# A change to a kernel

A Trainium2 kernel in raw Bass. Each change is traced through the code before it is run; then its result is given, and at the end why.

## The inputs

From the reference program:

~~~python
D_MODEL = 2048
BATCH = 1
SEQ = 256
DEPTH = 2
HEAD_DIM = 128
N_SLOTS = D_MODEL // HEAD_DIM
N_EVEN = (DEPTH + 1) // 2
N_ODD = DEPTH // 2
NSA_HEADS = 8
NSA_GROUPS = 2
NSA_HPG = NSA_HEADS // NSA_GROUPS
CMP_BLOCK = 32
CMP_STRIDE = 16
CMP_HIDDEN = 256
SEL_BLOCK = 64
SEL_TOP_N = 16
WINDOW = 512
MLA_HEADS = 8
MLA_Q_RANK = 512
MLA_KV_RANK = 256
MLA_NOPE = 128
MLA_ROPE = 64
MLA_V = 128
DSA_HEADS = 16
DSA_KV_HEADS = 4
IDX_HEADS = 16
IDX_DIM = 64
IDX_ROPE = 32
DSA_TOPK_MAX = 256
REL_BUCKETS = 32
REL_MAX_DIST = 128
FFN_HIDDEN = 4096
CONV_WIDTH = 3
ROPE_THETA = 10000.0
EPS = 1e-6
Q_BLOCK = 128
NEG = -1e30
FORCE = 1e9
EVEN_COLS = NSA_HEADS * HEAD_DIM + 6 * NSA_GROUPS * HEAD_DIM + 3 * NSA_HEADS + MLA_Q_RANK + MLA_KV_RANK + MLA_ROPE
EVEN_OUT = NSA_HEADS * HEAD_DIM + MLA_HEADS * MLA_V
ODD_COLS = DSA_HEADS * HEAD_DIM + 2 * DSA_KV_HEADS * HEAD_DIM + IDX_HEADS * IDX_DIM + IDX_DIM + IDX_HEADS
ODD_OUT = DSA_HEADS * HEAD_DIM
~~~

The reference program's inputs, by name, type and shape:

~~~text
x: float32 [1, 256, 2048]
c: float32 [1, 2048]
rel_bias: float32 [32, 16]
ada_w: float32 [2, 2, 2048, 6144]
ada_b: float32 [2, 2, 6144]
norm_g: float32 [2, 2, 2048]
ev_w_in: float32 [1, 2048, 3416]
ev_w_out: float32 [1, 2048, 2048]
nsa_qk_g: float32 [1, 2, 128]
cmp_pe: float32 [1, 2, 32, 128]
cmp_w1: float32 [1, 2, 4096, 256]
cmp_b1: float32 [1, 2, 256]
cmp_w2: float32 [1, 2, 256, 128]
cmp_b2: float32 [1, 2, 128]
mla_q_norm_g: float32 [1, 512]
mla_kv_norm_g: float32 [1, 256]
mla_w_uq: float32 [1, 512, 1536]
mla_w_ukv: float32 [1, 256, 2048]
mla_nope_g: float32 [1, 2, 128]
mla_rope_g: float32 [1, 2, 64]
od_w_in: float32 [1, 2048, 4176]
od_w_out: float32 [1, 2048, 2048]
dsa_qk_g: float32 [1, 2, 128]
ffn_w_up: float32 [2, 2048, 8192]
ffn_conv_w: float32 [2, 3, 8192]
ffn_conv_b: float32 [2, 8192]
ffn_w_down: float32 [2, 4096, 2048]
~~~

## The kernel

This version passes the check below. Parts that the changes do not touch are left out, as marked.

~~~python
import math
from contextlib import ExitStack, contextmanager
import numpy as np
import concourse.bass as bass
from concourse import mybir
F32 = mybir.dt.float32
F32R = mybir.dt.float32r
ALU = mybir.AluOpType
ACT = mybir.ActivationFunctionType
AX_X = mybir.AxisListType.X
P = 128
D = 2048
S = 256
ST = S // P
KT = D // P
HD = 128
NSA_H, NSA_G, MLA_H, DSA_H, DSA_KV = 8, 2, 8, 16, 4
Q_RANK, KV_RANK, ROPE = 512, 256, 64
# ... lines 19 to 21 left out
CMP_BLOCK, CMP_STRIDE, CMP_HID = 32, 16, 256
NCMP = S // CMP_STRIDE - 1
# ... lines 24 to 45 left out
EARLY_GATE = 8
# ... lines 47 to 49 left out
ROWS = {}
# ... lines 51 to 53 left out
    ROWS[_name] = (_at, _n)
# ... lines 55 to 59 left out
PRM = CB_COL + 2 * 2 * FT
C_ID, C_CAUSAL = 0, P
# ... lines 62 to 68 left out
C_COLS = C_FLIP + P
# ... lines 70 to 72 left out
def constants():
    t = np.arange(S)
    con = np.zeros((P, C_COLS), np.float32)
# ... lines 76 to 107 left out
        self.handle, self.n = handle, 0
class Lane:
    def __init__(self, eng):
        self.eng, self.last = eng, None
    def done(self, ins, sig):
        ins.then_inc(sig.handle, 1)
        sig.n = sig.n + 1
        self.last = (sig, sig.n)
    def after(self):
        if self.last is not None:
            self.eng.wait_ge(self.last[0].handle, self.last[1])
# ... lines 119 to 130 left out
        self.last = (tail, tail.n)
# ... lines 132 to 141 left out
def even_middle():
    mla = [("mla", b, j) for b in range(3) for j in range(Q_RANK // P)] + [("mla", b, j) for b in range(3, 7) for j in range(2)]
    late = mla[-6:]
    mla, mix = mla[:-6], []
# ... lines 146 to 150 left out
def trunk_program(nc, x, c, rel_bias, ada_w, ada_b, norm_g, ev_w_in, ev_w_out, nsa_qk_g, cmp_pe, cmp_w1, cmp_b1,
# ... lines 152 to 164 left out
    with ctx:
# ... lines 166 to 172 left out
        with nc.sbuf_tensor("hT", [P, KT, S], F32) as hT:
# ... lines 174 to 182 left out
        con = sb("con", [P, C_COLS])
        prm = sb("prm", [P, PRM])
# ... lines 185 to 203 left out
        wide, side, kT, kpT, qT, knT, qpT, L, PT = layout(
# ... lines 205 to 221 left out
        ps = ctx.enter_context(nc.psum_tensor("ps", [P, 8, 512], F32))
# ... lines 223 to 229 left out
        KVF = MLA_H * 2 * HD
        QF = MLA_H * (HD + ROPE)
        kvf = side[:, 0:ST * KVF].rearrange("p (t n) -> p t n", t=ST)
# ... lines 233 to 242 left out
        kc = wide[0:NCMP, tail + 768:tail + 1024]
        vc = wide[0:NCMP, tail + 1024:tail + 1280]
        hid = wide[:, tail + 1280:tail + 1400].rearrange("p (a k r) -> p a k r", a=2, k=2)
        kcT = wide[:, tail + 1400:tail + 1400 + NSA_G * NCMP]
# ... lines 247 to 267 left out
        mean_q, mean_k = (st[:, 0:48].rearrange("p (t n) -> p t n", t=ST)[:, :, c0:c1] for c0, c1 in ((0, 16), (16, 24)))
# ... lines 269 to 314 left out
        MOD_REST = ([(2, k) for k in range(KT)] + [(t, k) for k in range(KT) for t in (0, 1)],
# ... lines 316 to 333 left out
            return acc[:, 2, j * NB:(j + 1) * NB]
        CMP_REST = 0
        def unit_in_step(n_sub, m):
# ... lines 337 to 343 stand in the diff
            for kind, h in units:
                key = (kind == "mla", h)
                if key != last:
                    n, last = n + 1, key
                res.append(n)
            return res
        class Att:
            def __init__(self, tag, units):
# ... lines 352 to 364 left out
                self.kt = [h + (NSA_H if kind == "mla" else 0) for kind, h in (units[n] for n in self.first_of)]
        EVA, ODA = Att("ev", EV_UNITS), Att("od", OD_UNITS)
        LAG = 3
        S_B, T_B, O_B, Q_B = 4, 5, 6, 7
        def q_cols(att, n):
# ... lines 370 to 372 left out
            if kind == "mla":
# ... lines 374 to 475 left out
        def _(pool):
# ... lines 477 to 501 left out
            for n in range(4):
# ... lines 503 to 523 left out
                if n % 2 == 0:
# ... lines 525 to 527 left out
                    att, rest = (EVA, ODA)[n // 2], rest[ahead:]
                    for m in range(len(att.units)):
# ... lines 530 to 532 left out
                        for t, off, nk in ((1, 0, S), (0, S, P)):
                            if att.units[m][0] == "cmp":
                                off, nk = t * NCMP, NCMP
                            l = L[:, m % 4, off:off + nk]
                            ins = nc.gpsimd.tensor_scalar(l, l, rw[:, m % 3, t:t + 1], None, ALU.mult)
# ... lines 538 to 544 stand in the diff
                    return
                q = qh[n]
                kind, h = units[n]
                if q >= 1:
                    pe.wait_ge(att.q_ok.handle, q)
                rotated = sum(1 for u in units[:n] if u[0] == "mla")
                if rotated:
                    pe.wait_ge(att.r_ok.handle, rotated)
# ... lines 553 to 558 stand in the diff
                    ins = nc.tensor.transpose(ps[:, Q_B, t * P:(t + 1) * P], col, ident)
                lane.done(ins, att.q_raw)
            def rotary(n):
                if n >= len(units) or units[n][0] != "mla":
# ... lines 563 to 568 left out
                lane.done(ins, att.r_raw)
            def logits(n):
# ... lines 571 to 573 left out
                if kind == "mla":
# ... lines 575 to 578 left out
                if kind == "cmp":
                    g = h // (NSA_H // NSA_G)
                    for t in range(ST):
                        ins = nc.tensor.matmul(ps[:, b, t * P:t * P + NCMP], qs[:, t * P:(t + 1) * P],
                                               kcT[:, g * NCMP:(g + 1) * NCMP], start=True, stop=True)
                else:
                    for t, off, nk in ((1, 0, S), (0, S, P)):
                        parts = []
                        if kind == "mla":
# ... lines 588 to 600 left out
            def output(n):
# ... lines 602 to 607 left out
                if kind == "cmp":
                    for t in range(ST):
                        ins = nc.tensor.transpose(ps[0:NCMP, b, t * P:(t + 1) * P], p[:, t * NCMP:(t + 1) * NCMP], ident)
# ... lines 611 to 614 left out
                lane.done(ins, att.t_ok)
            def values(n):
                kind, h = units[n]
                q = qh[n]
                first, last = n in att.first_of, n in att.last_of
                if first and q >= 1:
# ... lines 621 to 626 left out
                if kind == "cmp":
                    ins = nc.tensor.matmul(o, vc[:, g * HD:(g + 1) * HD], PT[0:NCMP, n % 2, 0:S], start=first, stop=last)
                else:
                    v = {"slc": lambda t: ev[:, t, kv_col(3, g):kv_col(3, g) + HD],
                         "win": lambda t: ev[:, t, kv_col(5, g):kv_col(5, g) + HD],
                         "mla": lambda t: kvf[:, t, h * 2 * HD + HD:(h + 1) * 2 * HD],
                         "dsa": lambda t: od[:, t, O_V + g * HD:O_V + (g + 1) * HD]}[kind]
                    late = ps[:, O_B, P:S]
                    if first:
                        nc.tensor.matmul(late, v(1), PT[:, n % 2, 2 * P:3 * P], start=True, stop=False)
                        nc.tensor.matmul(late, v(0), PT[:, n % 2, P:S], start=False, stop=True)
                        ins = nc.tensor.matmul(ps[:, O_B, 0:P], v(0), PT[:, n % 2, 0:P], start=True, stop=True)
                    else:
                        nc.tensor.matmul(late, v(1), PT[:, n % 2, 2 * P:3 * P], start=False, stop=False)
                        ins = nc.tensor.matmul(o, v(0), PT[:, n % 2, 0:S], start=False, stop=last)
                lane.done(ins, att.o_ok)
# ... lines 643 to 648 stand in the diff
                    output(n - LAG)
                rotary(n + 1)
                for q, b in products_at(att, n):
                    pe.wait_ge(att.o_lo.handle, q + 1)
                    product(q, b)
# ... lines 654 to 657 left out
        def _(pe):
# ... lines 659 to 663 left out
            for r, (n, at) in enumerate(((ROWS_A, 0), (2 * CMP_BLOCK, PE_COL), (P, CW_COL), (P, CW_COL + P),
                                         (P, CW_COL + 2 * P), (P, CB_COL))):
                ins = nc.tensor.transpose(ps[:, r // 4, (r % 4) * P:(r % 4) * P + n], rows[0:n, r, :], con[0:n, C_ID:C_ID + n])
            lane.done(ins, prm_T)
            ins = nc.tensor.matmul(ps[0:SLOTS, 2, 0:REV], tbl[:, :], hotr, start=True, stop=True)
            lane.done(ins, rev_mm)
            for t in range(ST):
                for j in range(NCMP):
                    d0 = FWD0 + t * P - CMP_STRIDE * j - (CMP_BLOCK - 1)
                    ins = nc.tensor.matmul(ps[:, 3, (t * NCMP + j) * NSA_H:(t * NCMP + j + 1) * NSA_H],
                                           hotf[:, d0:d0 + P], tbl[:, 0:NSA_H], start=True, stop=True)
            lane.done(ins, cb_mm)
# ... lines 676 to 719 left out
            def rows_block(name, first, units, n, bank, left, extra=0, pairs_before=None, part=None):
                for u in range(*(part or (0, units))):
# ... lines 722 to 726 left out
                    for k in range(UK):
                        start, stop = u == 0 and k == 0, u == units - 1 and k == UK - 1
                        pe.wait_ge(hi_ok.handle, extra * UK + nth(name, first + u, k))
# ... lines 730 to 734 left out
                        pe.wait_ge(lo_ok.handle, extra * UK + nth(name, first + u, k))
                        for t in range(ST):
                            ins = nc.tensor.matmul(ps[:, bank + t, 0:n], left[0](u * UK + k, t), w_lo[:, k, :], start=False, stop=stop)
                    lane.done(ins, unit_used)
            def gate_rows(n, js=range(4)):
# ... lines 740 to 743 left out
                lane.done(ins, gate_red)
            def warm(products, bank):
                for _ in range(products):
                    nc.tensor.matmul(ps[:, bank, :], ones[:, :], con[:, 0:NB], start=True, stop=True)
            def keep_warm(n):
                bank = 3 if n % 2 == 0 else 1
                pe.wait_ge(res_out.handle, 4 * n + (2 if n % 2 == 0 else 3))
                warm(6, bank)
            def head_product(name, att, left):
                def product(q, b):
                    kt, at, start, stop = att.kt[q], 2 * q + b, q == 0, q == KT - 1
                    w_hi, w_lo = (x[:, (PLAN[name] + at) % RING, :] for x in (ring_hi, ring_lo))
                    pe.wait_ge(hi_ok.handle, nth(name, at, 0))
                    for t in range(ST):
                        hi, lo = (x(kt, t) for x in left)
                        nc.tensor.matmul(ps[:, 2 * b + t, :], hi, w_hi, start=start, stop=False)
                        nc.tensor.matmul(ps[:, 2 * b + t, :], lo, w_hi, start=False, stop=False)
                    pe.wait_ge(lo_ok.handle, nth(name, at, 0))
                    for t in range(ST):
# ... lines 763 to 771 stand in the diff
                gate_rows(n, range(2, 4))
                rows_block(name, 2 * KT, KT, NB, 4, left, part=(6, KT))
                pe.wait_ge(gate_ok.handle, 4 * n + 4)
                pe.wait_ge(res_out.handle, 4 * n + 1)
                rows_block(name, 3 * KT, KT, NB, 0, left, part=(0, 7))
                column_sums(n + 1)
                rows_block(name, 3 * KT, KT, NB, 0, left, part=(7, 12))
                column_turn(n + 1)
                rows_block(name, 3 * KT, KT, NB, 0, left, part=(12, KT))
# ... lines 781 to 863 left out
            def even_mixer():
# ... lines 865 to 876 left out
                def mix(units):
                    for kind, a, u in units:
# ... lines 879 to 885 left out
                        if kind == "mla" and a >= 2 and u == 0:
                            pe.wait_ge(mla_out.handle, a - 1)
                        wait_unit(g)
                        if kind == "cmp":
# ... lines 890 to 895 left out
                        else:
                            w = ring[:, g % RING, :].rearrange("p (k n) -> p k n", k=UK)
                            first, tiles = (0, Q_RANK // P) if a < 3 else (12, KV_RANK // P)
                            for k in range(UK):
                                kt = u * UK + k
                                for t in range(ST):
                                    left = (cqT if a < 3 else hT)[:, first + kt, t * P:(t + 1) * P]
                                    ins = nc.tensor.matmul(ps[:, 2 * (a % 2) + t, :], left, w[:, k, :],
                                                           start=kt == 0, stop=kt == tiles - 1)
                        lane.done(ins, unit_used)
# ... lines 906 to 910 left out
                for a in range(2):
                    for g in range(NSA_G):
                        o = ps[0:NCMP, 4 + a, g * HD:(g + 1) * HD]
                        for hc in range(2):
                            nc.tensor.matmul(o, hid[:, a, hc, g * NCMP:(g + 1) * NCMP], w2[:, a, hc, :], start=hc == 0, stop=False)
# ... lines 916 to 929 stand in the diff
            def odd_in():
                def pair_T(p):
# ... lines 932 to 935 left out
                    lane.done(ins, iq_T)
                def index_logits(hh):
# ... lines 938 to 942 left out
                    lane.done(ins, idx_mm)
                def beside(i):
                    if i == 59:
# ... lines 946 to 948 left out
                        lane.done(ins, ik_T)
# ... lines 950 to 1000 left out
        def _(act):
            lane = Lane(act)
            def run(sig_, out_, in_, f, chain=False, **kw):
                if chain:
                    lane.after()
                ins = nc.scalar.activation(out_, in_, f, **kw)
                if sig_ is not None:
                    lane.done(ins, sig_)
            def x_squares(b, scratch=sgate, half=None):
                for t in range(ST):
# ... lines 1011 to 1014 left out
                    run(xsq, scratch[:, 0:2, :].rearrange("p b s -> p (b s)"), x_sb[:, t, b * NB:(b + 1) * NB], ACT.Square, chain=True,
                        scale=D ** -0.5, accum_out=xst[:, b, t:t + 1])
# ... lines 1017 to 1091 left out
            def down(name, n, next_name):
                units = FT
                for u in range(units // 2):
                    act.wait_ge(up_pair.handle, 32 * (n // 2) + turns_for(u))
                    run(h_hi, act_hi[:, 2 * u:2 * u + 2, :], act_pair(u), ACT.Copy)
# ... lines 1097 to 1102 left out
                if n < 3:
                    run(None, root[:, :], ones[:, 0:1], ACT.Sqrt)
# ... lines 1105 to 1113 left out
                    else:
                        highs(name, (b + 1) * units + AHEAD + 10, min((b + 2) * units + AHEAD + 10, 4 * units))
                if next_name is not None:
# ... lines 1117 to 1123 stand in the diff
                        return
                    q = qh[n]
                    kind, h = units[n]
# ... lines 1127 to 1129 left out
                    if kind == "mla":
                        run(None, knT[:, :], ps[:, Q_B, S:2 * S], ACT.Copy, scale=prm[:, ROWS["nope_g"][0] + 1:ROWS["nope_g"][0] + 2])
                    g = {"dsa": 1, "mla": 2}.get(kind, 0)
                    run(att.q_ok, qT[:, q % 2, :], ps[:, Q_B, 0:S], ACT.Copy, scale=gs[:, g:g + 1])
                def rotary(n):
                    if n < len(units) and units[n][0] == "mla":
                        act.wait_ge(att.r_raw.handle, units[n][1] + 1)
                        run(att.r_ok, qpT[:, :], ps[0:ROPE, Q_B, 0:S], ACT.Copy, scale=(HD + ROPE) ** -0.5)
                def exps(n):
                    kind, h = units[n]
                    act.wait_ge(att.l_ok.handle, n + 1)
                    for t, off, nk in ((1, 0, S), (0, S, P)):
                        if kind == "cmp":
                            off, nk = t * NCMP, NCMP
                        run(att.p_ok if t == 0 else None, L[:, n % 4, off:off + nk], L[:, n % 4, off:off + nk], ACT.Exp, scale=-1.0,
                            bias=nmx[:, n % 3, t:t + 1], accum_out=sm[:, n % 3, t:t + 1])
                def probs(n):
# ... lines 1147 to 1150 left out
                    if kind == "cmp":
                        run(att.pt_ok, PT[0:NCMP, n % 2, 0:S], ps[0:NCMP, T_B, 0:S], ACT.Copy)
                    else:
                        run(att.pt_ok, PT[:, n % 2, :], ps[:, T_B, 0:3 * P], ACT.Copy)
                def rounded(n):
                    q = head_at(att, n, LAG + 2)
                    if q is not None:
                        act.wait_ge(att.o_ok.handle, n - LAG - 1)
                        raw = hT[:, att.kt[q], :]
                        run(att.o_out, raw, ps[:, O_B, 0:S], ACT.Copy)
# ... lines 1161 to 1166 stand in the diff
                        probs(n - LAG)
                    rotary(n + 1)
                    q = head_at(att, n, SPLIT_AT)
# ... lines 1170 to 1173 left out
            def even_in():
                def blk(j):
                    c0, n = EV_BLOCKS[j]
                    act.wait_ge(unit_used.handle, PLAN["ev_in"] + KT * (j + 1))
                    for t in range(ST):
                        run(proj_out if t == 1 else None, ev[:, t, c0:c0 + n], ps[:, 2 * (j % 2) + t, 0:n], ACT.Copy)
                def head_squares(c0, heads, col):
                    for t in range(ST):
                        lane.after()
                        for h in range(heads):
                            run(ev_sq, side[:, 3584 + h * HD:3584 + (h + 1) * HD], ev[:, t, c0 + h * HD:c0 + (h + 1) * HD], ACT.Square,
                                scale=HD ** -0.5, accum_out=st[:, col + heads * t + h:col + heads * t + h + 1])
                def roots(chain):
                    c0, c1 = EV_MEANS[chain]
                    act.wait_ge(ev_var.handle, chain + 1)
                    run(ev_sq, st[:, c0:c1], st[:, c0:c1], ACT.Sqrt)
                for i in range(AHEAD, len(EV_BLOCKS) * KT):
# ... lines 1191 to 1205 left out
                    if i == 110:
                        for b in range(2):
                            latent(3 + b, cqT[:, 2 * b:2 * b + 2, :], 4 + b, ROWS["qn_g"][0] + 2 * b)
                blk(len(EV_BLOCKS) - 1)
            def latent(turned, dst, bank, col):
                act.wait_ge(ek_T.handle, turned)
                for k in range(2):
                    run(ek_ok, dst[:, k, :], ps[:, bank, k * S:(k + 1) * S], ACT.Copy, scale=prm[:, col + k:col + k + 1])
            def even_mixer():
                latent(5, hT[:, 12:14, :], 5, ROWS["kvn_g"][0])
                act.wait_ge(ek_T.handle, 6)
                for b in range(2):
                    run(ek_ok, kT[:, 2 * b:2 * b + 2, :], ps[:, 6 + b, :].rearrange("p (k s) -> p k s", k=2), ACT.Copy,
                        scale=prm[:, ROWS["nsa_g"][0] + 1:ROWS["nsa_g"][0] + 2])
                run(ek_ok, kpT[:, :], ps[0:ROPE, 3, 0:S], ACT.Copy)
                for t in range(ST):
                    lane.after()
                    for h in range(4):
                        run(ev_sq, side[:, 3584 + h * HD:3584 + (h + 1) * HD], ev[:, t, NB + h * HD:NB + (h + 1) * HD], ACT.Square,
                            scale=HD ** -0.5, accum_out=st[:, 24 + 4 * t + h:25 + 4 * t + h])
                act.wait_ge(ev_var.handle, 4)
                run(ev_sq, st[:, 24:32], st[:, 24:32], ACT.Sqrt)
                run(gates_raw, ev[:, :, E_GATE:E_GATE + 3 * NSA_H], ev[:, :, E_GATE:E_GATE + 3 * NSA_H], ACT.Sigmoid)
                def hidden(a):
                    act.wait_ge(fold_mm.handle, a + 1)
                    for hc in range(2):
                        col = ROWS["b1"][0] + 2 * a + hc
                        run(hid_ok, hid[:, a, hc, :], ps[:, 7, (2 * a + hc) * 32:(2 * a + hc) * 32 + NSA_G * NCMP], ACT.Gelu_apprx_tanh,
                            bias=prm[:, col:col + 1])
# ... lines 1235 to 1245 stand in the diff
                        for h in heads:
                            q0, k0 = h * (HD + ROPE), h * 2 * HD
                            for j, src, wd in (((0, qf[:, t, q0:q0 + HD], HD), (1, qf[:, t, q0 + HD:q0 + HD + ROPE], ROPE)) if b < 3
                                               else ((2, kvf[:, t, k0:k0 + HD], HD),)):
                                run(mla_sq, msq[:, n % 6, 0:wd], src, ACT.Square, chain=n % 6 == 0, scale=wd ** -0.5,
                                    accum_out=st[:, 24 * t + 8 * j + h:24 * t + 8 * j + h + 1])
                                n += 1
                act.wait_ge(ev_nrm.handle, 16)
                for kind, a, u in MIX:
                    if (kind, u) == ("cmp", 15):
                        if a == 1:
# ... lines 1257 to 1280 stand in the diff
                    act.wait_ge(unit_used.handle, PLAN["od_in"] + KT * (j + 1))
                    for t in range(ST):
                        run(proj_out if t == 1 else None, od[:, t, c0:c0 + n], ps[:, 2 * (j % 2) + t, 0:n], ACT.Copy)
                    if j in OD_NORMED:
                        lane.after()
                        for t in range(ST):
                            for h in range(4):
                                col = 8 * OD_NORMED.index(j) + 4 * t + h
                                run(od_sq, squared[:, 4 * t + h, :], od[:, t, c0 + h * HD:c0 + (h + 1) * HD], ACT.Square,
                                    scale=HD ** -0.5, accum_out=st[:, col:col + 1])
                def roots(j):
                    jj = OD_NORMED.index(j)
                    act.wait_ge(od_var.handle, jj + 1)
                    run(od_sq, st[:, 8 * jj:8 * jj + 8], st[:, 8 * jj:8 * jj + 8], ACT.Sqrt)
                def query_pair(p):
# ... lines 1296 to 1298 left out
                    run(iq_ok, iqT[:, p % 2, :], ps[:, 4 + p % 2, 0:S], ACT.Copy)
# ... lines 1300 to 1304 left out
                for i in range(AHEAD, len(OD_BLOCKS) * KT):
                    high("od_in", i, w=UK * OD_BLOCKS[i // KT][1])
                    if i == 30:
                        run(ident_ok, ident_r[:, :], ident, ACT.Copy)
# ... lines 1309 to 1322 left out
                    if i == 118:
                        act.wait_ge(dk_T.handle, 1)
                        for j in range(DSA_KV):
                            run(dk_ok, dsa_kT[:, :, j * HD:(j + 1) * HD],
                                ps[:, 4 + j // 2, (j % 2) * S:(j % 2 + 1) * S].rearrange("p (t s) -> p t s", t=ST), ACT.Copy,
                                scale=prm[:, ROWS["dsa_g"][0] + 1:ROWS["dsa_g"][0] + 2])
                run(None, root[:, :], ones[:, 0:1], ACT.Exp)
                blk(len(OD_BLOCKS) - 1)
            def up_tile(f, before, r, s, extra=0):
# ... lines 1332 to 1334 left out
                for gv in range(2):
                    run(up_conv if gv == 1 else None, cbuf[:, b, gv, :],
                        ps[:, 4 * s + 2 * gv + q // 2, (q % 2) * S:(q % 2 + 1) * S], ACT.Identity,
                        bias=cw_now[:, s, 3, gv, q:q + 1], scale=cw_now[:, s, 2, gv, q:q + 1])
                act.wait_ge(gconv.handle, extra + (32 * f + before + 1))
                run(up_silu, sgate[:, b, :], cbuf[:, b, 0, :], ACT.Silu)
            def up(name, f):
                def one_pass(i):
                    for s in range(2):
                        first = isinstance(i, int) and s == 0
                        for u in range(2 * KT):
                            if not (first and u < AHEAD):
                                high(name, 2 * KT * s + u, i * (4 * KT))
                            if not first and u % 8 == 5:
# ... lines 1349 to 1359 left out
            for n in range(4):
                normed(n)
                if n == 0:
                    even_in()
                    even_mixer()
# ... lines 1365 to 1371 stand in the diff
                    down(f"down{n // 2}", n, "od_in" if n == 1 else None)
        @block.vector
        def _(dve):
            lane = Lane(dve)
            v = nc.vector
            def put(ins, sig_=None):
                lane.done(ins, sig_ if sig_ is not None else dve_s)
            dve.wait_ge(prm_T.handle, 1)
            for a, b in ((0, ROWS_A), (PE_COL, PE_COL + 2 * CMP_BLOCK), (CW_COL, 4 * P), (4 * P, PRM)):
                put(v.tensor_copy(prm[:, a:b], ps[:, a // 512, a % 512:a % 512 + b - a]), prm_ok)
            dve.wait_ge(rev_mm.handle, 1)
            put(v.tensor_tensor(rev, ps[0:SLOTS, 2, 0:REV], negrow, ALU.add), rev_ok)
            lane.after()
            for j, (name, sc) in enumerate((("nsa_g", HD ** -0.5), ("dsa_g", HD ** -0.5), ("nope_g", (HD + ROPE) ** -0.5))):
                put(v.tensor_scalar(gs[:, j:j + 1], prm[:, ROWS[name][0]:ROWS[name][0] + 1], sc, None, ALU.mult))
            dve.wait_ge(cs_ok.handle, 1)
            def mod_unit(m, t, col, extra=0):
                slot, landed_, before = mod_slot(m)
                dve.wait_ge(landed_, extra * (4 if m < FIRST_MOD else 8) + 16 * (before + 1))
                lane.after()
# ... lines 1392 to 1395 left out
            def first_sums():
                sums_cleared(-1)
                def one_pass(i):
                    lane.after()
# ... lines 1400 to 1463 left out
            def columns(n):
                dve.wait_ge(cols_done.handle, n + 1)
                shift, scale = (ps[:, sums_bank(n) + t, :].rearrange("p (b g r) -> p g b r", b=4, g=4)[:, :, :, 0] for t in range(2))
# ... lines 1467 to 1501 left out
            def heads_out(name, n, next_name):
                late = len(MOD_REST[n]) - rest_at[n]
# ... lines 1504 to 1521 left out
            def down(name, n, next_name):
# ... lines 1523 to 1532 left out
                late = len(MOD_REST[n]) - rest_at[n] + (EARLY_GATE if n == 1 else 0)
                def more(u0, u1):
                    for u in range(u0, u1):
                        low(name, u)
                        if u < 4 * units - 4 and due(u - units, 3 * units - 4, late):
# ... lines 1538 to 1555 left out
            def rotate(x1, x2, cos, sin, tmp, sig_):
                a, b, c_, d_ = tmp
                lane.after()
# ... lines 1559 to 1561 left out
                put(v.tensor_tensor(d_, x2, cos, ALU.mult))
                lane.after()
                put(v.tensor_tensor(x1, a, b, ALU.subtract))
# ... lines 1565 to 1571 stand in the diff
                    dve.wait_ge(att.s_ok.handle, n + 1)
                    if n >= 4:
                        dve.wait_ge(att.t_ok.handle, n - 3)
                    lane.after()
                    src = ps[:, S_B, :]
                    l = L[:, n % 4, :]
                    for t, off, nk in ((1, 0, S), (0, S, P)):
                        if kind == "cmp":
                            i0, o, b = src[:, t * P:t * P + NCMP], l[:, t * NCMP:(t + 1) * NCMP], cbias[:, t, :, h]
                        else:
                            i0, o = src[:, off:off + nk], l[:, off:off + nk]
                            b0 = 0 if t == 1 else P
                            b = causal[:, b0:S] if kind == "mla" else bias[:, h, b0:S]
                        put(v.tensor_tensor_reduce(o, i0, b, -1.0, -TAKEN, ALU.add, ALU.min, nmx[:, n % 3, t:t + 1]),
                            att.l_ok if t == 0 else None)
                def weights(n):
                    kind, h = units[n]
                    dve.wait_ge(att.p_ok.handle, n + 1)
                    lane.after()
                    gated = kind in ("cmp", "slc", "win")
                    put(v.reciprocal(rw[:, n % 3, :], sm[:, n % 3, :]), None if gated else att.w_ok)
                    if gated:
                        lane.after()
                        col = E_GATE + 3 * h + ("cmp", "slc", "win").index(kind)
                        put(v.tensor_tensor(rw[:, n % 3, :], rw[:, n % 3, :], ev[:, :, col], ALU.mult), att.w_ok)
                def remainder(n):
                    q = head_at(att, n, LAG + 2)
                    if q is not None:
                        dve.wait_ge(att.o_hi.handle, q + 1)
                        put(v.tensor_tensor(hT_lo[:, att.kt[q], :].rearrange("p (t s) -> p t s", t=ST),
# ... lines 1602 to 1607 stand in the diff
                        logits(n)
                    remainder(n)
                    q = head_at(att, n, SPLIT_AT + 1)
                    if q is not None:
                        lows(name, 2 * q, 2 * q + 2)
                    if unit_in_step(n_sub, n):
                        rest_unit(n_sub)
            def even_in():
                H2 = ROPE // 2
                def flat_keys():
                    dve.wait_ge(ek_T.handle, 1)
                    for a in range(2):
                        for g in range(NSA_G):
                            for hh in range(2):
                                src = ps[:, 6 + a, g * S + 16 * hh:g * S + 16 * hh + 240].rearrange("p (j l) -> p j l", l=16)
                                dst = flat[:, a, 16 * hh:16 * hh + 16, g * NCMP:(g + 1) * NCMP].rearrange("p l j -> p j l")
                                pe_ = prm[:, PE_COL + a * 32 + 16 * hh:PE_COL + a * 32 + 16 * hh + 16]
                                put(v.tensor_tensor(dst, src, pe_.unsqueeze(1).broadcast_to([P, NCMP, 16]), ALU.add), flat_ok)
                    for a in range(2):
                        put(v.tensor_copy(flat[:, a, :, 30:32], con[:, C_COS64:C_SIN64].rearrange("p (l r) -> p l r", r=2)), flat_ok)
# ... lines 1628 to 1631 left out
                def inverse(chain):
                    c0, c1 = EV_MEANS[chain]
                    dve.wait_ge(ev_sq.handle, (9, 16, 25, 34)[chain])
                    put(v.reciprocal(st[:, c0:c1], st[:, c0:c1]))
                    lane.after()
# ... lines 1637 to 1676 left out
            def even_mixer():
# ... lines 1678 to 1683 left out
                dve.wait_ge(mla_sq.handle, 32)
                put(v.tensor_scalar(mean_q, mean_q, EPS, None, ALU.add), mla_var)
                dve.wait_ge(mla_sq.handle, 32 + 1)
                put(v.reciprocal(mean_q, mean_q))
                lane.after()
                for t in range(ST):
                    q3 = qf[:, t, :].rearrange("p (h d) -> p h d", h=MLA_H)
                    scale_heads(q3[:, :, 0:HD], mean_q[:, t, 0:8], MLA_H, mla_nrm)
                    scale_heads(q3[:, :, HD:HD + ROPE], mean_q[:, t, 8:16], MLA_H, mla_nrm)
                    lane.after()
                    put(v.tensor_tensor(q3[:, :, HD:HD + ROPE], q3[:, :, HD:HD + ROPE],
                                        ropeg[:, 0:ROPE].unsqueeze(1).broadcast_to([P, MLA_H, ROPE]), ALU.mult), mla_nrm)
                    cos, sin = (con[:, c0 + t * H2:c0 + (t + 1) * H2].unsqueeze(1).broadcast_to([P, MLA_H, H2])
                                for c0 in (C_COS64, C_SIN64))
                    tmp = [L[:, :, :].rearrange("p b s -> p (b s)")[:, j * 256:(j + 1) * 256].rearrange("p (h d) -> p h d", h=MLA_H)
                           for j in range(4)]
                    rotate(q3[:, :, HD:HD + H2], q3[:, :, HD + H2:HD + ROPE], cos, sin, tmp, mla_nrm)
                dve.wait_ge(kc_sq.handle, 2)
                put(v.tensor_scalar(st[0:NCMP, 60:62], st[0:NCMP, 60:62], EPS, None, ALU.add), kc_var)
                put(v.tensor_copy(vc[:, :], ps[0:NCMP, 5, 0:NSA_G * HD]), vc_ok)
                dve.wait_ge(kc_sq.handle, 3)
                put(v.reciprocal(st[0:NCMP, 60:62], st[0:NCMP, 60:62]))
                lane.after()
                for g in range(NSA_G):
                    put(v.tensor_scalar(kc[:, g * HD:(g + 1) * HD], ps[0:NCMP, 4, g * HD:(g + 1) * HD], st[0:NCMP, 60 + g:61 + g],
# ... lines 1709 to 1721 stand in the diff
                    iq3 = od[:, t, O_IQ:O_IK].rearrange("p (h d) -> p h d", h=IDX_H)[:, h0:h0 + 8, :]
                    cos, sin = (con[:, c0 + t * Hf:c0 + (t + 1) * Hf].unsqueeze(1).broadcast_to([P, 8, Hf]) for c0 in (C_COS32, C_SIN32))
                    tmp = [side[:, 3088 + j * 128:3088 + (j + 1) * 128].rearrange("p (h d) -> p h d", h=8) for j in range(4)]
                    rotate(iq3[:, :, 0:Hf], iq3[:, :, Hf:2 * Hf], cos, sin, tmp, None)
                def rope_key(t):
                    cos, sin = (con[:, c0 + t * Hf:c0 + (t + 1) * Hf] for c0 in (C_COS32, C_SIN32))
                    ik = od[:, t, O_IK:O_IW]
                    rotate(ik[:, 0:Hf], ik[:, Hf:2 * Hf], cos, sin, [side[:, 3600 + j * Hf:3600 + (j + 1) * Hf] for j in range(4)], None)
                def key_and_weights():
                    lane.after()
# ... lines 1732 to 1734 left out
                def head_sum(hh):
                    dve.wait_ge(irel.handle, hh + 1)
                    lane.after()
# ... lines 1738 to 1746 left out
                def mask_sums():
                    lane.after()
# ... lines 1749 to 1818 left out
            def up(name, f):
# ... lines 1820 to 1826 left out
                def one_pass(i):
                    loop_cs(n, i)
                    j = 0
                    for s in range(2):
                        first = isinstance(i, int) and s == 0
                        put(v.tensor_copy(cw_now[:, s, 0:3, :, :], cw4[:, :, :, four(i, 8, 4 * s)]), cw_ok)
                        put(v.tensor_copy(cw_now[:, s, 3, :, :], cb3[:, :, four(i, 8, 4 * s)]), cw_ok)
                        for u in range(2 * KT):
                            if not (first and u < AHEAD):
                                low(name, 2 * KT * s + u, i * (4 * KT))
                            if not first and u % 8 == 5:
# ... lines 1838 to 1849 left out
            for n in range(4):
# ... lines 1851 to 1853 left out
                if n == 0:
                    even_in()
                    even_mixer()
# ... lines 1857 to 1863 stand in the diff
                    down(f"down{n // 2}", n, "od_in" if n == 1 else None)
INPUTS = ["x", "c", "rel_bias", "ada_w", "ada_b", "norm_g", "ev_w_in", "ev_w_out", "nsa_qk_g", "cmp_pe", "cmp_w1", "cmp_b1",
          "cmp_w2", "cmp_b2", "mla_q_norm_g", "mla_kv_norm_g", "mla_w_uq", "mla_w_ukv", "mla_nope_g", "mla_rope_g",
# ... lines 1867 to 1877 left out
~~~

## The check

Each version is built for the chip and then run in the instruction-level simulator with its race detector on. The run must end, and the outputs must be finite and agree with the reference within bounds. A version can fail by a data race, a semaphore race, a deadlock, NaN or inf, wrong values, a read of memory that it has not written, or a refusal by the build. The simulator fills memory that was never written with NaN and refuses most reads of bytes that still belong to an earlier tile.

## Change 1, to the kernel above

~~~diff
--- before.py
+++ after.py
@@ -337,7 +337,7 @@
             return m % 2 == 1 or m in (8, 16, 24) if n_sub == 0 else m % 4 != 3
         EV_UNITS = []
         for h in range(NSA_H):
-            EV_UNITS += [("cmp", h), ("slc", h), ("win", h), ("mla", h)]
+            EV_UNITS += [("slc", h), ("win", h), ("cmp", h), ("mla", h)]
         OD_UNITS = [("dsa", h) for h in range(DSA_H)]
         def qheads(units):
             n, res, last = -1, [], None
@@ -538,7 +538,7 @@
                         lane.done(ins, att.scaled)
                 for args in rest:
                     load(*args)
-        def pe_attention(pe, lane, att, product):
+        def pe_attention(pe, lane, att, product, in_front):
             units, qh = att.units, att.qh
             def queries(n):
                 if n >= len(units) or n not in att.first_of:
@@ -553,6 +553,8 @@
                 if kind == "dsa":
                     pe.wait_ge(od_nrm.handle, 4 + 2 * (h // 4))
                 if kind == "mla":
+                    if h == 0:
+                        pe.wait_ge(mla_nrm.handle, 10)
                     for t in range(ST):
                         nc.tensor.transpose(ps[:, Q_B, S + t * P:S + (t + 1) * P], kvf[:, t, h * 2 * HD:h * 2 * HD + HD], ident)
                 for t, col in enumerate(q_cols(att, n)):
@@ -643,6 +645,8 @@
             queries(0)
             queries(1)
             for n in range(len(units) + PRODUCT_AT):
+                if n in in_front:
+                    in_front[n]()
                 if n < len(units):
                     logits(n)
                 if 0 <= n - LAG < len(units):
@@ -763,9 +767,16 @@
                         ins = nc.tensor.matmul(ps[:, 2 * b + t, :], left[0](kt, t), w_lo, start=False, stop=stop)
                     lane.done(ins, unit_used)
                 return product
+            def turn_compressed():
+                pe.wait_ge(kc_ok.handle, 2)
+                for g in range(NSA_G):
+                    ins = nc.tensor.transpose(ps[:, 6, g * NCMP:(g + 1) * NCMP], kc[:, g * HD:(g + 1) * HD], con[0:NCMP, C_ID:C_ID + NCMP])
+                lane.done(ins, kc_T)
+                pe.wait_ge(kcT_ok.handle, 1)
+                pe.wait_ge(vc_ok.handle, 1)
             def heads_out(name, n, att):
                 left = parts_of_heads(att)
-                pe_attention(pe, lane, att, head_product(name, att, left))
+                pe_attention(pe, lane, att, head_product(name, att, left), {2: turn_compressed} if n == 0 else {})
                 gate_rows(n, range(0, 2))
                 rows_block(name, 2 * KT, KT, NB, 4, left, part=(0, 6))
                 pe.wait_ge(gate_ok.handle, 4 * n + 2)
@@ -916,14 +927,6 @@
                         ins = nc.tensor.matmul(o, ones[0:1, 0:NCMP], b2[0:1, a * HD:(a + 1) * HD], start=False, stop=True)
                 lane.done(ins, kc_T)
                 mix(MIX_LATE[4:])
-                pe.wait_ge(kc_ok.handle, 2)
-                for g in range(NSA_G):
-                    ins = nc.tensor.transpose(ps[:, 6, g * NCMP:(g + 1) * NCMP], kc[:, g * HD:(g + 1) * HD], con[0:NCMP, C_ID:C_ID + NCMP])
-                lane.done(ins, kc_T)
-                warm(5, 7)
-                pe.wait_ge(kcT_ok.handle, 1)
-                pe.wait_ge(vc_ok.handle, 1)
-                pe.wait_ge(mla_nrm.handle, 10)
                 pe.wait_ge(gates_ok.handle, 1)
                 pe.wait_ge(ev_nrm.handle, 16)
                 heads_out("ev_out", 0, EVA)
@@ -1117,7 +1120,7 @@
                     highs(next_name, 0, 4)
             def squares(sig_, col, src, width):
                 run(sig_, scr[:, 0:width], src, ACT.Square, chain=True, scale=width ** -0.5, accum_out=st[:, col:col + 1])
-            def attention(att, name):
+            def attention(att, name, in_front):
                 units, qh = att.units, att.qh
                 def queries(n):
                     if n >= len(units) or n not in att.first_of:
@@ -1161,6 +1164,8 @@
                         run(att.o_hi, head_both(att, q), raw.rearrange("p (t s) -> p t s", t=ST), ACT.Copy, chain=True)
                 queries(0)
                 for n in range(len(units) + LAG + 2):
+                    if n in in_front:
+                        in_front[n]()
                     rounded(n)
                     queries(n + 1)
                     if 0 <= n - LAG < len(units):
@@ -1235,11 +1240,12 @@
                 def quarter(a):
                     act.wait_ge(unit_used.handle, mix_end("cmp", a, 15))
                     run(quarter_ok, quarters[:, a, :], ps[:, 4 + a, 0:CMP_HID], ACT.Copy)
-                def mla_block(b):
+                def mla_evict(b):
                     act.wait_ge(unit_used.handle, mix_end("mla", b, 3 if b < 3 else 1))
                     for t in range(ST):
                         d = qf[:, t, b * NB:(b + 1) * NB] if b < 3 else kvf[:, t, (b - 3) * NB:(b - 2) * NB]
                         run(mla_out if t == 1 else None, d, ps[:, 2 * (b % 2) + t, :], ACT.Copy)
+                def mla_squares(b):
                     heads = {0: (0, 1), 1: (2, 3, 4), 2: (5, 6, 7)}.get(b, (2 * (b - 3), 2 * (b - 3) + 1))
                     n = 0
                     for t in range(ST):
@@ -1257,24 +1263,30 @@
                             hidden(0)
                         quarter(a)
                     elif kind == "mla" and u == (3 if a < 3 else 1):
-                        mla_block(a)
+                        mla_evict(a)
+                        mla_squares(a)
                         if a == 2:
                             act.wait_ge(mla_var.handle, 1)
                             run(mla_sq, mean_q, mean_q, ACT.Sqrt)
+                mla_evict(4)
                 hidden(1)
+                mla_squares(4)
                 act.wait_ge(kc_T.handle, 1)
                 for g in range(NSA_G):
                     run(kc_sq, scr[0:NCMP, g * HD:(g + 1) * HD], ps[0:NCMP, 4, g * HD:(g + 1) * HD], ACT.Square, scale=HD ** -0.5,
                         accum_out=st[0:NCMP, 60 + g:61 + g])
                 act.wait_ge(kc_var.handle, 1)
                 run(kc_sq, st[0:NCMP, 60:62], st[0:NCMP, 60:62], ACT.Sqrt)
-                for b in (4, 5, 6):
-                    mla_block(b)
-                act.wait_ge(mla_var.handle, 2)
-                run(mla_sq, mean_k, mean_k, ACT.Sqrt)
-                act.wait_ge(kc_T.handle, 2)
-                run(kcT_ok, kcT, ps[:, 6, 0:NSA_G * NCMP], ACT.Copy, scale=prm[:, ROWS["nsa_g"][0] + 1:ROWS["nsa_g"][0] + 2])
-                attention(EVA, "ev_out")
+                for b in (5, 6):
+                    mla_evict(b)
+                    mla_squares(b)
+                def key_roots():
+                    act.wait_ge(mla_var.handle, 2)
+                    run(mla_sq, mean_k, mean_k, ACT.Sqrt)
+                def compressed():
+                    act.wait_ge(kc_T.handle, 2)
+                    run(kcT_ok, kcT, ps[:, 6, 0:NSA_G * NCMP], ACT.Copy, scale=prm[:, ROWS["nsa_g"][0] + 1:ROWS["nsa_g"][0] + 2])
+                attention(EVA, "ev_out", {0: key_roots, 2: compressed})
             def odd_in():
                 def blk(j):
                     c0, n = OD_BLOCKS[j]
@@ -1365,7 +1377,7 @@
                     heads_out("ev_out", n, "up0")
                 elif n == 2:
                     odd_in()
-                    attention(ODA, "od_out")
+                    attention(ODA, "od_out", {})
                     heads_out("od_out", n, "up1")
                 else:
                     up(f"up{n // 2}", n // 2)
@@ -1565,7 +1577,7 @@
                 put(v.tensor_tensor(x2, c_, d_, ALU.add), sig_)
             def scale_heads(x3, r, heads, sig_):
                 put(v.tensor_tensor(x3, x3, r.unsqueeze(2).broadcast_to([P, heads, x3.shape[2]]), ALU.mult), sig_)
-            def attention(att, name, n_sub):
+            def attention(att, name, n_sub, in_front):
                 units, qh = att.units, att.qh
                 def logits(n):
                     kind, h = units[n]
@@ -1602,6 +1614,8 @@
                                             hT[:, att.kt[q], :].rearrange("p (t s) -> p t s", t=ST),
                                             head_both(att, q).bitcast(F32), ALU.subtract), att.o_lo)
                 for n in range(len(units) + LAG + 3):
+                    if n in in_front:
+                        in_front[n]()
                     if 0 <= n - 1 < len(units):
                         weights(n - 1)
                     if n < len(units):
@@ -1709,13 +1723,14 @@
                                         None, ALU.mult), kc_ok)
                 dve.wait_ge(mla_sq.handle, 32 + 16 + 1)
                 put(v.tensor_scalar(mean_k, mean_k, EPS, None, ALU.add), mla_var)
-                dve.wait_ge(mla_sq.handle, 32 + 16 + 2)
-                put(v.reciprocal(mean_k, mean_k))
-                lane.after()
-                for t in range(ST):
-                    scale_heads(kvf[:, t, :].rearrange("p (h d) -> p h d", h=MLA_H)[:, :, 0:HD], mean_k[:, t, :], MLA_H, mla_nrm)
+                def scale_mla_keys():
+                    dve.wait_ge(mla_sq.handle, 32 + 16 + 2)
+                    put(v.reciprocal(mean_k, mean_k))
+                    lane.after()
+                    for t in range(ST):
+                        scale_heads(kvf[:, t, :].rearrange("p (h d) -> p h d", h=MLA_H)[:, :, 0:HD], mean_k[:, t, :], MLA_H, mla_nrm)
                 dve.wait_ge(bias_ok.handle, 8)
-                attention(EVA, "ev_out", 0)
+                attention(EVA, "ev_out", 0, {1: scale_mla_keys})
             def odd_in():
                 Hf = IDX_ROPE // 2
                 def rope_heads(t, h0):
@@ -1857,7 +1872,7 @@
                     heads_out("ev_out", n, "up0")
                 elif n == 2:
                     odd_in()
-                    attention(ODA, "od_out", 2)
+                    attention(ODA, "od_out", 2, {})
                     heads_out("od_out", n, "up1")
                 else:
                     up(f"up{n // 2}", n // 2)
~~~

### Trace

1. Hunks in order.
- EV_UNITS: per head, cmp,slc,win,mla becomes slc,win,cmp,mla. This touches the L slots m%4, PT slots n%2, and the accumulation in bank O_B=6.
- PE attention: gains `in_front`; `queries` for mla head 0 gains a wait for mla_nrm 10.
- `turn_compressed`: the kc transposes into bank 6, with waits kc_ok 2, kcT_ok 1 and vc_ok 1, now run in front of step 2. The old block before `heads_out` goes, with `warm(5, 7)` and the mla_nrm wait.
- ACT: `mla_block` is split into evict and squares; block 4's eviction moves before `hidden(1)` and its squares after it. Key roots go in front of step 0 and the kcT copy in front of step 2.
- DVE: `scale_mla_keys` (reciprocal and scale of kvf) goes in front of step 1.
- Odd calls pass `{}`.

2. Semaphore counts for mla_sq. Query blocks 0, 1, 2 give 2 tiles × 2 × (2,3,3) heads = 8+12+12 = 32. The mean_q Sqrt gives 33. Key blocks 3 to 6 give 4 each, total 49 = 32+16+1, which is DVE's wait before the mean_k EPS add. `key_roots` gives 50 = 32+16+2. The split does not change the order of blocks, so the values stand.

3. Does the early `mla_evict(4)` deadlock? `late = mla[-6:]` holds blocks 4, 5, 6, two units each. ACT now needs block 4's two units before `hidden(1)` supplies its hid_ok. PE runs `mix(MIX_LATE[4:])` after the hid matmuls, so entries 0 to 3, which include block 4, come earlier. Whether they stand before the wait on hid_ok is in lines 906 to 910, left out. Block 4 itself needs mla_out 3, which blocks 0 to 2 supply. No cycle is shown.

4. Squares of block 4 write msq and st columns 18, 19, 42 and 43 (24t+16+h). The kc squares write scr and st 60:62. The st columns are disjoint. The placement of msq and scr is left out; kc starting at tail+768 = 6*128 fits an msq in front of it, but no overlap is shown either way.

5. Key chain across engines. DVE puts mla_var 2 before `attention`. ACT does `queries(0)`, then `key_roots` waits for mla_var 2 and gives mla_sq 50. DVE step 0 needs s_ok 1, which PE logits(0) gives from qT, after ACT's q_ok 1. DVE step 1 then runs `scale_mla_keys`. mla_nrm: per t two query scalings, one ropeg multiply and one signalled result of `rotate` = 4, so 8 for two tiles, plus 2 key scalings = 10. PE waits for 10 in the queries of unit 3 (h==0), before its kvf and qf transposes. DVE's progress to step 1 needs only PE logits(0), which precedes that wait in any in-loop placement. No cycle there.

6. Compressed chain. PE step 2: kc_ok 2 is given by DVE before attention. Transposes go to `ps[:, 6, 0:30]`, kc_T becomes 2, ACT step 2 copies kcT, and kcT_ok lets PE go on to logits(2), now the first cmp unit (index 2). Does bank 6 hold an attention output at that time? `output(n - LAG)` starts at n=3 and values need PT from it, so the first write of O_B comes after step 2, and the kcT_ok wait orders ACT's read before it. ACT at step 2 reaches `compressed` having needed only the logits of units 0 and 1. This closes. vc_ok is also waited for before values(2).

7. Other index users. DVE logits, exps and Pool scaling pick `kind` from units[n]; the gate column uses the index of the kind, not the position. `key = (kind == "mla", h)` keeps slc, win and cmp of one head in one q head: units 0,1,2 have q=0, unit 3 has q=1. Hence first_of is now the slc unit and last_of the cmp unit. L slot 2 and PT slot 0 serve unit 2; their handshakes are by n. This closes.

8. Accumulation in bank 6: does `values` work with slc as first? Before, unit 0 was cmp: one matmul on `o` with `start=first`. `o` is the operand used with PT columns 0:S, so it covers 256 columns. Slc and win then added with start=False. The non-cmp first branch served only mla and dsa, where each head has one unit.
Now values(0), slc, first=True, runs:
- `matmul(late, v(1), ..., start=True, stop=False)`: late is `ps[:, O_B, P:S]`; bits of columns 128:256 are set.
- `matmul(late, v(0), ..., start=False, stop=True)`: adds to them.
- `matmul(ps[:, O_B, 0:P], v(0), ..., start=True, stop=True)`: start=True on columns 0:128.
By the Trainium skill's PSUM page, a first_mm matmul clears the written-bits of the whole 2 KiB bank on the quadrants it writes, and leaves the data. All 128 partitions are written, so columns 128:256 keep the slc sum but their bits are clear; only 0:128 are set.

9. values(1), win, first=False: `matmul(late, v(1), PT[:, n % 2, 2 * P:3 * P], start=False, stop=False)`. The bits of 128:256 are clear, so this overwrites the slc sum. It sets the bits, and the next matmul on `o` with v(0) adds in both halves. values(2), cmp, start=False, adds to both halves. Result: columns 0:128 hold slc+win+cmp; columns 128:256 hold win+cmp, with slc lost.

10. Does anything between re-set the bits? Lines 621 to 626 are left out, but they stand before the branch and cannot come between the third matmul of slc and its end. `lane.done(ins, att.o_ok)` follows. The interleaved head products go to banks 0 to 3, logits to 4, transposes to 5 and queries to 7; no matmul that would help writes bank 6. Within values(0) alone the result is right, which is why mla and dsa (first and last at once) stay correct.

11. Middle and last heads: units 16,17,18 (h=4) and 28,29,30 (h=7) repeat the pattern. All eight NSA heads lose the gated selected-block term for tokens 128 to 255. The values stay finite, as every byte was written. The loss enters ev_out and the residual stream of the first layer.

12. Weighing. The semaphore chains of steps 5 and 6 close; steps 3 and 4 leave only unseen lines. The fault of steps 8 and 9 is certain on every schedule, because the PE queue runs its matmuls in program order. The forecast is wrong finite values: a whole branch is absent from half the tokens of eight heads.

Verdict before the run: it gives wrong values (chance of passing: 5 in 100).

### Result

The version failed with a data race.

~~~text
PsumBankConflict: PSUM bank conflict (core 0): PE WRITE(ps) and the earlier DVE READ(ps) both use PSUM bank 4, partitions 0-31, and nothing orders them: the earlier instruction is DVE instruction #283 and engine PE is only synchronized with DVE instructions through #279.
Prior Instruction I-18221 : DVE TensorScalarPtr out=[dt.float32@wide_set+7728:[[8352, 15], [1, 128]]] in=[dt.float32@ps_set+2176:[[4096, 15], [1, 128]], dt.float32@st_set+61:[[64, 15], [1, 1]]] op0=AluOpType.mult reverse0=False op1=AluOpType.bypass reverse1=False apply_transpose=False is_tensor_scalar_addr=False is_scalar_tensor_tensor=False is_tensor_tensor_scan=False negate_second_output=False  update:S[kc_ok]++1
Current Instruction I-4926 :  PE Matmult wait:S[ev_q_ok]>=1 out=[dt.float32@ps_set+2048:[[4096, 128], [1, 256]]] in=[dt.float32@kT_set:[[1024, 128], [1, 256]], dt.float32@qT_set+128:[[512, 128], [1, 128]]] start_tensor_calc=True stop_tensor_calc=True tile_size=(128, 128) tile_position=(0, 0) 
~~~

## Trying a fix

DVE #283 reads `ps` from 2176 = 4·512+128 with `st` 61: the g=1 scaling of the `kc` loop, reading bank 4 and raising `kc_ok` to 2. The PE matmul waits for `ev_q_ok` 1 and writes at 2048, the start of bank 4 (`S_B`): `logits(0)`. Change 1 moved `pe.wait_ge(kc_ok.handle, 2)` into `turn_compressed`, in front of step 2; step 0 therefore reuses the bank with PE synchronized only through #279. Step 6 placed `kc_ok` without noticing this reuse. A repair must wait before `logits(0)`; an entry at step 0 still lets `queries(0)` run ahead and keeps the transposes at step 2. Steps 8 and 9 found a separate fault, also mended: a first unit that is not the last needs one start over all of `o`.

~~~diff
--- before.py
+++ after.py
@@ -635,11 +635,11 @@
                          "dsa": lambda t: od[:, t, O_V + g * HD:O_V + (g + 1) * HD]}[kind]
                     late = ps[:, O_B, P:S]
-                    if first:
+                    if first and last:
                         nc.tensor.matmul(late, v(1), PT[:, n % 2, 2 * P:3 * P], start=True, stop=False)
                         nc.tensor.matmul(late, v(0), PT[:, n % 2, P:S], start=False, stop=True)
                         ins = nc.tensor.matmul(ps[:, O_B, 0:P], v(0), PT[:, n % 2, 0:P], start=True, stop=True)
                     else:
-                        nc.tensor.matmul(late, v(1), PT[:, n % 2, 2 * P:3 * P], start=False, stop=False)
-                        ins = nc.tensor.matmul(o, v(0), PT[:, n % 2, 0:S], start=False, stop=last)
+                        nc.tensor.matmul(o, v(0), PT[:, n % 2, 0:S], start=first, stop=False)
+                        ins = nc.tensor.matmul(late, v(1), PT[:, n % 2, 2 * P:3 * P], start=False, stop=last)
                 lane.done(ins, att.o_ok)
             queries(0)
@@ -769,5 +769,4 @@
                 return product
             def turn_compressed():
-                pe.wait_ge(kc_ok.handle, 2)
                 for g in range(NSA_G):
                     ins = nc.tensor.transpose(ps[:, 6, g * NCMP:(g + 1) * NCMP], kc[:, g * HD:(g + 1) * HD], con[0:NCMP, C_ID:C_ID + NCMP])
@@ -777,5 +776,6 @@
             def heads_out(name, n, att):
                 left = parts_of_heads(att)
-                pe_attention(pe, lane, att, head_product(name, att, left), {2: turn_compressed} if n == 0 else {})
+                front = {0: lambda: pe.wait_ge(kc_ok.handle, 2), 2: turn_compressed}
+                pe_attention(pe, lane, att, head_product(name, att, left), front if n == 0 else {})
                 gate_rows(n, range(0, 2))
                 rows_block(name, 2 * KT, KT, NB, 4, left, part=(0, 6))
~~~

The step 0 wait orders both `kc` reads before bank 4 is reused, and `kc_ok` depends on nothing in the attention loop, so no cycle appears. For slc, `o` starts all 256 columns and `late` adds; win and cmp add, and cmp stops the group. Mla and dsa keep their old branch. The remaining risk is another order that the removed `mla_nrm` wait supplied, likely in an aliased scratch buffer whose layout is left out. Chance of passing: 77 in 100.

The patched version passed the check.

The pass bears out the step 0 wait and the accumulation hunk together. Neither hunk ran alone, and the patched version was not run on a chip. The patch cures the fault: `logits(0)` no longer writes bank 4 ahead of `kc_ok` 2. The wait could also stand before `heads_out("ev_out", 0, EVA)`, but would then hold the first queries too. The forecast's aliasing risk was a guess at left-out lines. The text before the run was too strict on one point: a first unit that is not the last needs one start in the bank, on its first matmul, but that start need not cover all of `o`. By the written-bits rule the old first branch with `start=False` on its third matmul, and with `stop=False` on its second and third, would serve too; that form was not run.

## Why change 1 failed

Before change 1, PE did `pe.wait_ge(kc_ok.handle, 2)` before `heads_out("ev_out", 0, EVA)`, so one wait served two ends: it made `kc` ready for the transposes and it freed bank 4 for the logits. `ev_q_ok` does not replace it, since after change 1 ACT gives that count without waiting for `kc_ok` or for `mla_var` 2, which DVE raises after both `kc` reads: that wait now stands in `key_roots`, behind `queries(0)`. The old wait for `mla_nrm` 10 at the same place also freed bank 4, because DVE raises that count after both `kc` reads; change 1 moved it to the queries of unit 3, after `logits(0)`.

A chip would be at risk too. By the Trainium skill's PSUM page, a TensorE write and a VectorE read of one bank and quadrant at once raise an error and return wrong data. The columns also overlap, so an early write would destroy the raw `kc`.

The trace in hindsight. Step 6 went wrong. It closed the compressed chain with "kc_ok 2 is given by DVE before attention". That is DVE's program order and says nothing of when PE starts its own attention. Step 5 had noted that PE gives `logits(0)` from `qT`, and step 10 put logits in bank 4, but no step asked who still read bank 4. Step 6 tested the moved wait only against bank 6. The printed `ps[0:NCMP, 4, ...]` read signalling `kc_ok`, beside `S_B, T_B, O_B, Q_B = 4, 5, 6, 7`, showed the gap.

Steps 8 and 9 describe a real second fault by the written-bits rule. Its effect was not run: the failing run stopped at the first logits, and the patched version mends both faults. There a first unit that is not the last starts on all of `o`, then adds `v(1)` to `late`. Step 12 ranked this fault first by certainty, yet the unordered bank 4 write comes earlier in the PE stream than `values(0)`. Step 12 also repeated step 6's error by counting its chain as closed, so its forecast of wrong finite values missed the race that the check reported. The counts 32, 49, 50 and 10 hold.

To carry over. When a wait moves later on an engine's queue, list every buffer and PSUM bank whose last reads or writes its semaphore covers. Check that each conflicting access of that engine between the old place and the new one is still ordered by another wait, and do not check only the consumer that the wait seems to serve.
